# A change to a kernel

A Trainium2 kernel in raw Bass. Each change is traced through the code before it is run; then its result is given, and at the end why.

## The inputs

From the reference program:

~~~python
D_MODEL = 1024
BATCH = 1
SEQ = 1024
DEPTH = 1
DEC_BATCH = 8
DEC_SEQ = 1
PAST_LEN = 8192
PAGE_SIZE = 128
D_MLSTM = D_MODEL // 2
N_HEADS = 4
DK = D_MLSTM // N_HEADS
DV = DK
CHUNK = 128
D_CONV = D_MODEL - D_MLSTM
CONV_W = 31
D_IN = 4 * D_MLSTM + 2 * N_HEADS + 2 * D_CONV
N_GROUPS = 4
EXP_PER_GROUP = 8
N_EXPERTS = N_GROUPS * EXP_PER_GROUP
TOP_K = 2
D_EXPERT = 256
EPS = 1e-6
kernel_name = "hymba_mlstm_conformer_hiermoe_step"
_drawn_inputs = setup_inputs
def setup_inputs(seed: int = 0) -> dict:
    key = jax.random.key(seed)
    ks = jax.random.split(key, 32)
    f32 = jnp.float32
    def nrm(k, shape, scale):
        return jax.random.normal(k, shape, f32) * scale
    return {
        "x_prompt": nrm(ks[0], (BATCH, SEQ, D_MODEL), 1.0),
        "x_sample": nrm(ks[1], (DEC_BATCH, DEC_SEQ, D_MODEL), 1.0),
        "c_prompt": nrm(ks[2], (BATCH, D_MODEL), 1.0),
        "c_sample": nrm(ks[3], (DEC_BATCH, D_MODEL), 1.0),
        "state_mlstm_C": nrm(ks[4], (DEPTH, DEC_BATCH, N_HEADS, DK, DV), 0.1),
        "state_mlstm_n": nrm(ks[5], (DEPTH, DEC_BATCH, N_HEADS, DK), 0.1),
        "state_mlstm_m": nrm(ks[6], (DEPTH, DEC_BATCH, N_HEADS), 1.0),
        "cache_conv": nrm(ks[7], (DEPTH, DEC_BATCH, CONV_W - 1, D_CONV), 0.5),
        "w_ada": nrm(ks[8], (DEPTH, D_MODEL, 6 * D_MODEL), 0.5 * D_MODEL ** -0.5),
        "b_ada": nrm(ks[9], (DEPTH, 6 * D_MODEL), 0.02),
        "norm1_g": 1.0 + nrm(ks[10], (DEPTH, D_MODEL), 0.05),
        "w_in": nrm(ks[11], (DEPTH, D_MODEL, D_IN), D_MODEL ** -0.5),
        "b_igate": nrm(ks[12], (DEPTH, N_HEADS), 0.1),
        "b_fgate": 3.0 + nrm(ks[13], (DEPTH, N_HEADS), 0.5),
        "mh_norm_g": 1.0 + nrm(ks[14], (DEPTH, N_HEADS, DV), 0.05),
        "w_dw": nrm(ks[15], (DEPTH, CONV_W, 1, D_CONV), CONV_W ** -0.5),
        "b_dw": nrm(ks[16], (DEPTH, D_CONV), 0.02),
        "conv_ln_g": 1.0 + nrm(ks[17], (DEPTH, D_CONV), 0.05),
        "conv_ln_b": nrm(ks[18], (DEPTH, D_CONV), 0.02),
        "w_out": nrm(ks[19], (DEPTH, D_MODEL, D_MODEL), D_MODEL ** -0.5),
        "norm2_g": 1.0 + nrm(ks[20], (DEPTH, D_MODEL), 0.05),
        "w_grp_router": nrm(ks[21], (DEPTH, D_MODEL, N_GROUPS), D_MODEL ** -0.5),
        "b_grp_router": nrm(ks[22], (DEPTH, N_GROUPS), 0.01),
        "w_exp_router": nrm(ks[23], (DEPTH, D_MODEL, N_EXPERTS), D_MODEL ** -0.5),
        "b_exp_router": nrm(ks[24], (DEPTH, N_EXPERTS), 0.01),
        "w_gate": nrm(ks[25], (DEPTH, N_EXPERTS, D_MODEL, D_EXPERT), D_MODEL ** -0.5),
        "w_up": nrm(ks[26], (DEPTH, N_EXPERTS, D_MODEL, D_EXPERT), D_MODEL ** -0.5),
        "w_down": nrm(ks[27], (DEPTH, N_EXPERTS, D_EXPERT, D_MODEL), D_EXPERT ** -0.5),
        "final_g": 1.0 + nrm(ks[28], (D_MODEL,), 0.05),
    }
def setup_inputs(seed=0):
    import zlib
    import numpy as np
    out = dict(_drawn_inputs(seed))
    spreads = {}
    factors = {'mh_norm_g': 5.838,
     'b_dw': 6.632,
     'conv_ln_g': 6.049,
     'conv_ln_b': 8.0,
     'norm2_g': 3.067,
     'b_grp_router': 8.0,
     'b_exp_router': 8.0}
    for name, (base, spread) in spreads.items():
        noise = np.random.default_rng([zlib.crc32(name.encode()), seed]).standard_normal(out[name].shape)
        drawn = base * np.exp(spread * noise) if base else spread * noise
        out[name] = __import__('jax').numpy.asarray(drawn.astype(out[name].dtype))
    for name, factor in factors.items():
        out[name] = (out[name] * factor).astype(out[name].dtype)
    return out
~~~

## The kernel

This version passes the check below. Parts that the changes do not touch are left out, as marked.

~~~python
from contextlib import ExitStack
import concourse.bass as bass
from concourse import mybir
F32 = mybir.dt.float32
F32R = mybir.dt.float32r
BF16 = mybir.dt.bfloat16
I32 = mybir.dt.int32
ALU = mybir.AluOpType
ACT = mybir.ActivationFunctionType
AXX = mybir.AxisListType.X
P = 128
D = 1024
KD = D // P
T = 1024
NC_ = T // P
S = 8
NT = NC_ + 1
NTOK = T + S
TW = NTOK // 3
H = 4
DH = 128
CB = 4
CW = 31
PAD = CW - 1
ZW = PAD + T + S
SC = PAD + T
# ... lines 27 to 31 left out
U0, GB0, Q0, K0, V0, O0 = 0, 4, 8, 12, 16, 20
NZ = 24
VA = DH + 2
NG, EPG, NE, FE = 4, 8, 32, 256
NR = NG + NE
NOV = (2 * NTOK) // P
NOTOK = 4095
# ... lines 39 to 44 stand in the diff
NAG = 6 * D // AG
# ... lines 46 to 60 stand in the diff
STEP = {name: (engine, n + 1) for engine, names in STEPS.items() for n, name in enumerate(names.split())}
class Chain:
    def __init__(self, eng, sem):
        self.eng, self.sem, self.n, self.base = eng, sem, 0, None
# ... lines 65 to 71 left out
    def last(self, ins):
        self.n += 1
        ins.then_inc(self.sem, 1)
        return ins
    def wait(self):
        self.eng.wait_ge(self.sem, self.value())
def build(nc, x_prompt, x_sample, c_prompt, c_sample, C0, n0, m0, cache, w_ada, b_ada, norm1_g, w_in,
# ... lines 79 to 83 left out
    rows = [P] * NC_ + [S]
    x2_dram = nc.dram_tensor("x2_scratch", (NTOK, D), F32, kind="Internal").ap()
    h2_dram = nc.dram_tensor("h2_scratch", (NTOK, D), F32, kind="Internal").ap()
    list_dram = nc.dram_tensor("token_list", (P * MT, 1), I32, kind="Internal").ap()
    ye_dram = nc.dram_tensor("expert_results", (2 * NTOK, D), F32, kind="Internal").ap()
    with ExitStack() as ctx:
        sems = {}
        def sem(name):
            if name not in sems:
                sems[name] = ctx.enter_context(nc.semaphore(name))
            return sems[name]
        def step(name):
            return sem("steps_" + STEP[name][0])
        def after(name):
            return STEP[name][1]
# ... lines 99 to 101 left out
        def mark():
            marks_used[0] += 1
            return marks[0:1, marks_used[0] - 1:marks_used[0]]
        def sb(scope, name, shape, dt=F32):
            return scope.enter_context(nc.sbuf_tensor(name, shape, dt))
        def both(scope, raw, lo, shape):
            place = ExitStack()
            first = sb(place, raw, shape)
# ... lines 110 to 112 left out
        ps = ctx.enter_context(nc.psum_tensor("ps", [P, 8, 512], F32))
        marks = sb(ctx, "marks", [1, 64])
        rowmask = sb(ctx, "rowmask", [P, 1])
        ident = sb(ctx, "ident", [P, P])
        ones = sb(ctx, "ones", [P, P])
# ... lines 118 to 121 left out
        vT = sb(ctx, "vT", [P, NV])
        wdT = sb(ctx, "wdT", [P, CB, CW])
# ... lines 124 to 128 left out
        ssq = sb(ctx, "ssq", [P, 2, 2])
# ... lines 130 to 162 left out
        rows_ = sb(stG, "rows", [68, T])
# ... lines 164 to 187 left out
        utail = sb(st1, "utail", [PAD, CB * P])
        usam = sb(st1, "usam", [S, CB * P])
# ... lines 190 to 203 left out
        crow = sb(stL, "crow", [4 * PAD, 2, CB * P])
        crstd = sb(stL, "crstd", [P, NTOK])
        cT = sb(stL, "cT", [P, CB, S, CW])
        cprod = sb(stL, "cprod", [P, CB, S, CW])
# ... lines 208 to 213 left out
        fgb = sb(ctx, "fgb", [P, D])
# ... lines 215 to 244 left out
        thi = sb(st2, "thi", [P, 2, P], F32R)
        tlo = sb(st2, "tlo", [P, 2, P], F32R)
# ... lines 247 to 254 stand in the diff
        C0_CONV = 4 * H * DH + 2 * H
        SPLITS = NZ // 4
        CROUNDS = 2
        GROUND = 3
        def u_at(blk, w, n):
            return z[:, U0 + blk, w:w + n]
        def store_tile(sp, i):
            t = i
            sp.wait_ge(sem("x2_ready"), i + 1)
            sp.dma_start(x2_dram[t * P:t * P + rows[t], :], x2[0:rows[t], i % 2, :]).then_inc(sem(f"x2_out{i % 2}"), 16)
            sp.wait_ge(sem("h2_ready"), i + 1)
            sp.dma_start(h2_dram[t * P:t * P + rows[t], :], h2[0:rows[t], :]).then_inc(sem("h2_out"), 16)
        def bc(ap, n):
# ... lines 268 to 274 stand in the diff
            return z[0:S, U0 + i, 0:D]
        def on_all(h, n):
            return ident[0:n, h:h + 1].broadcast_to([n, P])
        def gate_rows(dve, chain):
            dve.wait_ge(sem("gates_ready"), 2)
            dve.wait_ge(step("softplus_ready"), after("softplus_ready"))
# ... lines 281 to 298 left out
            chain(dve.tensor_tensor(srow[:, 1, :], gf[:, T:NTOK], m0t[:, :], ALU.add))
            chain(dve.tensor_tensor(mrow[:, T:NTOK], srow[:, 1, :], gi[:, T:NTOK], ALU.max))
            chain.last(dve.tensor_tensor(srow[:, 1, :], srow[:, 1, :], mrow[:, T:NTOK], ALU.subtract))
            chain.last(dve.tensor_tensor(srow[:, 0, :], gi[:, T:NTOK], mrow[:, T:NTOK], ALU.subtract))
            chain.last(dve.tensor_scalar(srow[:, 2, :], mrow[:, T:NTOK], -1.0, None, ALU.mult))
            chain.wait()
            dve.memset(mark(), 0.0).then_inc(step("rows_in"), 1)
        def act_rest(act, chain):
# ... lines 307 to 317 stand in the diff
                                          bias=epst[:, :], scale=1.0 / (CB * P)))
                chain(act.activation(crstd[:, T:NTOK], ps[:, 5, 0:S], ACT.Ln, bias=epst[:, :], scale=1.0 / (CB * P)))
                act.activation(crstd[:, :], crstd[:, :], ACT.Exp, scale=-0.5).then_inc(step("crstd_ready"), 1)
            def conv_swish():
                act.wait_ge(step("conv_scaled"), after("conv_scaled"))
                for b in range(CB):
                    chain.last(act.activation(z[:, GB0 + b, PAD:ZW], z[:, GB0 + b, PAD:ZW], ACT.Silu,
                                              scale=vT[:, VLG + b:VLG + b + 1], bias=vT[:, VLB + b:VLB + b + 1]))
# ... lines 326 to 333 left out
            def sample_stage(c):
                if c == 0:
                    act.wait_ge(step("vtok_ps"), after("vtok_ps"))
                    act.activation(vtok[:, :], ps[0:S, 1, :], ACT.Copy).then_inc(step("vtok_ready"), 1)
                if c == 2:
                    act.wait_ge(step("nnew_ps"), after("nnew_ps"))
                    act.activation(ntok[:, :], ps[0:S * H, 1, 128:128 + DH], ACT.Copy).then_inc(step("nnew_ready"), 1)
                if c in (2, 3):
                    act.wait_ge(step("qc_ps"), after("qc_ps"))
# ... lines 343 to 346 left out
                if c == 3:
                    act.wait_ge(step("svar_ps"), after("svar_ps"))
                    chain(act.activation(sm[:, 8, :], ps[:, 0, 384:416], ACT.Ln, bias=epst[:, :], scale=1.0 / DH))
                    act.activation(sm[:, 8, :], sm[:, 8, :], ACT.Exp, scale=-0.5).then_inc(step("srstd_ready"), 1)
# ... lines 351 to 353 left out
            def tile_stats(i, n):
# ... lines 355 to 358 left out
                act.activation(ssq[0:n, b, 1:2], ssq[0:n, b, 1:2], ACT.Exp, scale=-0.5).then_inc(sem("rs2_ready"), 1)
# ... lines 360 to 366 left out
            for c in range(NC_):
# ... lines 368 to 373 left out
                act.wait_ge(sem("v_ps"), c + 1)
                if c:
# ... lines 376 to 381 stand in the diff
                for h in range(H):
                    act.activation(n2s[:, h, :], ps[:, h // 2, (h % 2) * VA:(h % 2) * VA + VA], ACT.Copy,
# ... lines 384 to 405 left out
        def dve_rest(dve, chain):
            def signal(name):
                chain.wait()
                dve.memset(mark(), 0.0).then_inc(step(name) if name in STEP else sem(name), 1)
            dve.wait_ge(step("rowsT_ps"), after("rowsT_ps"))
            for g in range(2):
                chain.last(dve.tensor_copy(rowsT[:, 4 * g:4 * g + 4, :],
                                           ps[:, 6 + g, 0:4 * 72].rearrange("p (c r) -> p c r", c=4)[:, :, 0:68]))
            chain.last(dve.tensor_copy(dec[:, :, :], ps[:, 6, 300:300 + H * NC_].rearrange("p (h c) -> p h c", h=H)))
# ... lines 415 to 451 stand in the diff
                                        crstd[:, :].rearrange("p (o n) -> p o n", o=1).broadcast_to([P, CB, NTOK]), ALU.mult))
                signal("conv_scaled")
            def sample_stage(c):
                q, k, v = (z[:, o:o + H, SC:ZW] for o in (Q0, K0, V0))
                w_, ai, em = (sB[:, :, f, :] for f in range(3))
                if c == 0:
                    dve.wait_ge(step("n0T_ps"), after("n0T_ps"))
# ... lines 459 to 467 left out
                if c == 1:
                    dve.wait_ge(step("qc_ps"), after("qc_ps"))
# ... lines 470 to 483 left out
                if c == 2:
                    dve.wait_ge(step("smean_ps"), after("smean_ps"))
# ... lines 486 to 489 left out
                if c == 4:
                    dve.wait_ge(step("srstd_ready"), after("srstd_ready"))
# ... lines 492 to 531 left out
            for c in range(NC_):
# ... lines 533 to 537 left out
                                         in1=wx[:, :, :], op0=ALU.mult, op1=ALU.mult).then_inc(sem("sT_ready"), 1)
                dve.wait_ge(sem("k_ps"), c + 1)
                if c:
# ... lines 541 to 546 stand in the diff
                dve.wait_ge(sem("n2_ready"), 4 * (c + 1))
                dve.tensor_tensor(num[:, :, :].rearrange("p (a h) d -> p a h d", a=2),
                                  ps[:, 4:6, 0:2 * VA].rearrange("p a (h d) -> p a h d", h=2),
                                  n2s[:, :, :].rearrange("p (a h) d -> p a h d", a=2), ALU.add).then_inc(sem("num_ready"), 1)
                dve.wait_ge(sem("kv_ps"), c + 1)
                for h in range(H):
                    dve.scalar_tensor_tensor(out=caug[:, h, :], in0=caug[:, h, :], scalar=dec[:, h, c:c + 1],
                                             in1=ps[:, 2 + h // 2, (h % 2) * VA:(h % 2) * VA + VA],
                                             op0=ALU.mult, op1=ALU.add).then_inc(sem("caug_ready"), 1)
# ... lines 556 to 566 left out
                chain.wait()
# ... lines 568 to 582 left out
                dve.tensor_tensor(featT[:, c % 2, :, :], ps[:, 4, :].rearrange("p (h t) -> p h t", h=H),
                                  z[:, O0:O0 + H, PAD + c * P:PAD + (c + 1) * P], ALU.mult).then_inc(sem("feat_ready"), 1)
                if c:
                    tile_x2(c - 1, P)
            dve.wait_ge(sem("caug_ready"), 1 + H * NC_)
            dve.memset(mark(), 0.0).then_inc(step("mlstm_done"), 1)
            tile_h2(NC_ - 2, P)
            tile_logits(NC_ - 2, P)
            for i, n in ((NC_ - 1, P), (NC_, S)):
                tile_x2(i, n)
                tile_h2(i, n)
# ... lines 594 to 622 stand in the diff
                        pe.wait_ge(sem("bcv_ready"), 3 * k + i)
                    for q in range(KD):
                        if k == 0:
                            out = ps[:, BB[0] + q // 4, (q % 4) * P:(q % 4 + 1) * P]
                            lhs = src[:, at + q, 0:1].broadcast_to([P, P])
                        else:
                            out, lhs = ps[0:S, BB[1] + q // 4, (q % 4) * P:(q % 4 + 1) * P], src[:, at + q, 1:9]
                        mm = pe.matmul(out, lhs, ident[:, :], start=True, stop=True)
                    mm.then_inc(sem("bcv_ps"), 1)
            def sample_stage(c):
                pe.wait_ge(sem("n2_ready"), 4 * (c + 1))
                if c == 0:
                    pe.wait_ge(sem("n0_in"), 16)
                    pe.transpose(ps[:, 0, 0:S * H], ntok[:, :], ident[0:S * H, 0:S * H]).then_inc(step("n0T_ps"), 1)
                    for h in range(H):
                        mm = pe.transpose(ps[0:S, 1, h * DH:(h + 1) * DH], z[:, V0 + h, SC:ZW], ident[:, :])
                    mm.then_inc(step("vtok_ps"), 1)
                if c == 1:
# ... lines 641 to 646 left out
                    mm.then_inc(step("qc_ps"), 1)
                if c == 2:
                    pe.transpose(ps[0:S * H, 1, 128:128 + DH], sm[:, 11, :], ident[:, :]).then_inc(step("nnew_ps"), 1)
                    pe.matmul(ps[:, 0, 320:352], ones[:, :], sm[:, 6, :], start=True, stop=True).then_inc(step("smean_ps"), 1)
                if c == 3:
                    pe.matmul(ps[:, 0, 384:416], ones[:, :], sm[:, 7, :], start=True, stop=True).then_inc(step("svar_ps"), 1)
                if c in (3, 4, 5, 6):
                    for b in (2 * c - 6, 2 * c - 5):
                        if c == 3:
                            pe.wait_ge(step("srstd_ready"), after("srstd_ready"))
# ... lines 657 to 660 left out
            sample_read = {0: (once("vtok_ready"), once("snew_ready")), 1: (once("sh_ready"),),
                           2: (once("nnew_ready"), once("ssq_ready")), 3: ((sem("cnew_ready"), 2 * H),),
                           4: ((sem("cnew_ready"), 4 * H),), 5: ((sem("cnew_ready"), 6 * H),),
                           6: ((sem("cnew_ready"), 8 * H),)}
            def out_proj(i, n):
                if i < NC_:
                    pe.wait_ge(sem("feat_ready"), i + 1)
                if i == 0:
                    pe.wait_ge(sem("wout_in"), 16)
                    pe.wait_ge(step("conv_done"), after("conv_done"))
                if i == NC_:
                    pe.wait_ge(step("feats_ready"), after("feats_ready"))
# ... lines 673 to 689 left out
            def router(i, n):
# ... lines 691 to 694 left out
                    pe.wait_ge(sem("logit_ready"), i)
                if i == 0:
                    pe.wait_ge(sem("wr_in"), 64)
# ... lines 698 to 704 stand in the diff
                    for reader, count in sample_read[c - 1]:
                        pe.wait_ge(reader, count)
                    pe.wait_ge(sem("n2_ready"), 4 * c)
                    pe.wait_ge(sem("caug_ready"), 1 + H * c)
# ... lines 709 to 717 left out
                for h in range(H):
                    mm = pe.transpose(ps[:, 3, h * P:(h + 1) * P], z[:, V0 + h, tok], ident[:, :])
                mm.then_inc(sem("v_ps"), 1)
                for h in range(H):
# ... lines 722 to 734 stand in the diff
                    if c >= 3:
                        pe.wait_ge(sem("logit_ready"), c - 2)
                else:
                    pe.wait_ge(step("crstd_ready"), after("crstd_ready"))
# ... lines 739 to 786 left out
        def moe_loads(sp):
# ... lines 788 to 790 left out
            sp.dma_start(fgb[:, :], final_g.rearrange("(o n) -> o n", o=1).broadcast_to([P, D])).then_inc(sem("fg_in"), 16)
# ... lines 792 to 801 left out
            sp.wait_ge(step("nov_ready"), after("nov_ready"))
            np_ = sp.value_load(nov[0:1, 0:1], min_val=0, max_val=NOV // 2)
            further(0, 0, NE - 1)
            with sp.Fori(PAIRS, PAIRS + NOV // 2) as r:
                with sp.If(np_ + PAIRS > r):
                    for b in range(2):
# ... lines 808 to 824 stand in the diff
        def y_out(sp, t):
            sp.wait_ge(sem("of_ready"), t + 1)
            sp.dma_start(y_d[t], of[0:rows[t], t % 2, :]).then_inc(sem(f"y_out{t % 2}"), 16)
        def moe_pool(pool, chain):
            pool.wait_ge(step("lists_zero"), after("lists_zero"))
            pool.dma_start(list_dram.rearrange("(p m) o -> p (m o)", p=P), lists[:, :]).then_inc(sem("list_init"), 16)
            pool.wait_ge(step("stage1_over"), after("stage1_over"))
# ... lines 832 to 834 left out
            pool.wait_ge(step("sidx_ready"), after("sidx_ready"))
            for t in range(NT):
                for c in range(2):
                    pool.indirect_dma_start(
                        out=list_dram, out_offset=bass.IndirectOffsetOnAxis(ap=sidx[0:rows[t], c, t:t + 1], axis=0),
                        in_=tokid[0:rows[t], c, t:t + 1], in_offset=None).then_inc(sem("list_done"), 16)
            pool.wait_ge(sem("list_done"), 16 * 2 * NT)
            pool.dma_start(lists[:, :], list_dram.rearrange("(p m) o -> p (m o)", p=P)).then_inc(sem("lists_in"), 16)
            def gather(e, b, free):
# ... lines 844 to 847 left out
                pool.tensor_tensor(passed[0:1, 0:1], ones[0:1, 0:1], ones[0:1, 0:1], ALU.add).then_inc(sem("gcur_ready"), 1)
# ... lines 849 to 852 left out
            def scatter(e, b, free):
# ... lines 854 to 858 left out
                pool.tensor_tensor(passed[0:1, 1:2], ones[0:1, 0:1], ones[0:1, 0:1], ALU.add).then_inc(sem("scur_ready"), 1)
# ... lines 860 to 868 left out
            pool.wait_ge(step("glists_ready"), after("glists_ready"))
# ... lines 870 to 886 left out
            pool.wait_ge(step("nov_ready"), after("nov_ready"))
# ... lines 888 to 893 left out
        def moe_act(act, chain):
            act.wait_ge(step("gmax_ready"), after("gmax_ready"))
            act.activation(gb_[:, :, :], gb_[:, :, :], ACT.Exp).then_inc(step("gexp_ready"), 1)
            act.wait_ge(step("ediff_ready"), after("ediff_ready"))
            act.activation(r9[:, 5, :], r9[:, 5, :], ACT.Exp).then_inc(step("eexp_ready"), 1)
            def e_hi(e, b, landed, free):
# ... lines 900 to 902 left out
                act.activation(ehi[:, b, :, :], eraw[:, b, :, :], ACT.Copy).then_inc(sem("ehi_ready"), 1)
            def d_hi(e, b, free):
                if free is not None:
                    act.wait_ge(sem("down_ps"), free)
                act.activation(dhi[:, b, :, :], draw[:, b, :, :], ACT.Copy).then_inc(sem("ehi_ready"), 1)
# ... lines 908 to 918 left out
            def y_copy(e, b, free):
# ... lines 920 to 922 left out
                act.activation(ysb[:, b, 0:512], ps[:, 4 + 2 * b, :], ACT.Copy).then_inc(sem("y_sb"), 1)
# ... lines 924 to 947 left out
            act.wait_ge(step("nov_ready"), after("nov_ready"))
# ... lines 949 to 954 left out
            act.wait_ge(step("experts_done"), after("experts_done"))
            act.preload_act_table_set(LNEXP)
            for t in range(NT):
                b, m = t % 2, rows[t]
# ... lines 959 to 965 stand in the diff
            def signal(name):
                chain.wait()
                dve.memset(mark(), 0.0).then_inc(step(name) if name in STEP else sem(name), 1)
            def by9(ap, n):
                return ap.rearrange("p (t o) -> p t o", o=1).broadcast_to([P, NT, n])
            def cols(ap, n):
                return ap.rearrange("p (o n) -> p o n", o=1).broadcast_to([P, NT, n])
# ... lines 973 to 996 left out
            chain.wait()
# ... lines 998 to 1003 left out
            dve.wait_ge(step("gexp_ready"), after("gexp_ready"))
            chain(dve.tensor_reduce(r9[:, 3, :], gb_[:, :, :], AXX, ALU.add))
            dve.wait_ge(step("eexp_ready"), after("eexp_ready"))
# ... lines 1007 to 1013 left out
            dve.wait_ge(step("rank_ps"), after("rank_ps"))
# ... lines 1015 to 1022 left out
            chain.wait()
            chain(dve.tensor_reduce(ov[:, 0, :], thr[:, :, :], AXX, ALU.add))
            chain.last(dve.memset(ov[:, 3, :], 0.0))
            chain.wait()
# ... lines 1027 to 1048 left out
            chain.wait()
# ... lines 1050 to 1057 left out
            dve.tensor_scalar(glists[:, :], lists[:, :], 1, None, ALU.logical_shift_right).then_inc(step("glists_ready"), 1)
# ... lines 1059 to 1071 left out
            def y_copy(e, b, free):
# ... lines 1073 to 1075 left out
                dve.tensor_copy(ysb[:, b, 512:D], ps[:, 5 + 2 * b, :]).then_inc(sem("y_sb"), 1)
# ... lines 1077 to 1097 left out
            for b in range(2):
                dve.wait_ge(sem(f"ye_out{b}"), np_ * 16 + 16 * PAIRS)
                dve.wait_ge(sem(f"xg_in{b}"), np_ * 16 + 16 * (PAIRS + 1))
# ... lines 1101 to 1118 stand in the diff
            pe.matmul(ps[:, 1, 0:NT * NE], ustrict[:, :], m, start=True, stop=True)
            pe.matmul(ps[:, 0, 0:NT * NE], ones[:, :], m, start=True, stop=True).then_inc(step("rank_ps"), 1)
            def x_transpose(e, b, landed):
                pe.wait_ge(sem(f"xg_in{b}"), landed)
                pe.wait_ge(sem("xlo_ready"), e)
                for k in range(KD):
                    mm = pe.transpose(ps[:, k // 4, (k % 4) * P:(k % 4 + 1) * P], xg[:, b, k * P:(k + 1) * P], ident[:, :])
# ... lines 1126 to 1175 left out
            pe.wait_ge(step("nov_ready"), after("nov_ready"))
# ... lines 1177 to 1214 left out
                sp.wait_ge(sem("z_done"), m * 4 + 2 * u)
# ... lines 1216 to 1233 left out
            sp.wait_ge(sem("z_done"), NZ + 2)
# ... lines 1235 to 1242 left out
            sp.wait_ge(sem("tails_ready"), 2)
# ... lines 1244 to 1318 left out
        def _(act):
# ... lines 1320 to 1343 left out
                act.wait_ge(sem("z_done"), j + 1)
                act.activation(whi[:, v, :, :], wraw[:, u, :, v * P:(v + 1) * P], ACT.Copy)\
                   .then_inc(sem("whi_ready"), 1)
            def evac(j, v):
                act.wait_ge(sem("z_done"), j + 3)
                act.activation(z[:, bass.ds(j, 1), PAD:ZW].rearrange("p o (c n) -> p (o c) n", c=3),
                               ps[:, 3 * v:3 * v + 3, 0:TW], ACT.Copy).then_inc(sem("z_evac"), 1)
# ... lines 1351 to 1356 left out
            for _ in range(2):
                act.activation(mark(), epst[0:1, 0:1], ACT.Copy).then_inc(sem("z_evac"), 1)
            hi(0, 0, 0, 16)
            mod_rows(0)
            for k in range(KD):
                act.wait_ge(sem("hf_ready"), k + 1)
                act.activation(hhi[:, k, :], hf[:, k, :], ACT.Copy).then_inc(sem("hhi_done"), 1)
# ... lines 1364 to 1367 left out
            act.wait_ge(sem("z_evac"), 2 + 4 * CROUNDS)
            for b in range(CB):
                act.activation(z[:, GB0 + b, PAD:ZW], z[:, GB0 + b, PAD:ZW], ACT.Sigmoid).then_inc(sem("sig_gb"), 1)
# ... lines 1371 to 1376 left out
            act.wait_ge(step("gates_ps"), after("gates_ps"))
# ... lines 1378 to 1382 left out
            act.activation(mark(), epst[0:1, 0:1], ACT.Copy).then_inc(sem("gates_ready"), 1)
# ... lines 1384 to 1386 left out
            act.activation(gt[:, :], gt[:, :], ACT.Ln, bias=ones[0:H, 0:1]).then_inc(step("softplus_ready"), 1)
            split_rounds(GROUND, GROUND + 1)
            act.wait_ge(step("rows_in"), after("rows_in"))
# ... lines 1390 to 1392 left out
            chain.wait()
            act.activation(mark(), epst[0:1, 0:1], ACT.Copy).then_inc(step("srow_ready"), 1)
            act.wait_ge(step("rowsT_ps"), after("rowsT_ps"))
            act.wait_ge(sem("m_out"), 32)
            split_rounds(GROUND + 1, SPLITS - 1)
            for q in range(3):
                n, m = q + 1, SPLITS - 1
# ... lines 1400 to 1409 stand in the diff
            chain = Chain(dve, sem("dve_chain"))
            dve.memset(modr[:, :], 0.0).then_inc(step("modr_zero"), 1)
            dve.memset(epst[:, :], EPS).then_inc(step("dve_consts"), 1)
            dve.memset(lists[:, :], NOTOK).then_inc(step("lists_zero"), 1)
            chain(dve.memset(rowmask[:, :], 0.0))
            chain.last(dve.memset(rowmask[0:S, :], 1.0))
            dve.wait_ge(step("c9T_ps"), after("c9T_ps"))
            dve.tensor_copy(c9T[:, :, :], ps[:, 4, 0:16 * KD].rearrange("p (k r) -> p k r", k=KD)[:, :, 0:9])\
               .then_inc(step("c9T_ready"), 1)
            dve.wait_ge(step("vT_ps"), after("vT_ps"))
# ... lines 1420 to 1448 left out
            chain.wait()
# ... lines 1450 to 1465 left out
            dve.wait_ge(sem("z_evac"), 2 + 4 * CROUNDS)
            chain.last(dve.memset(z[:, U0:U0 + CB, 0:PAD], 0.0))
            dve.wait_ge(sem("sig_gb"), CB)
            chain(dve.tensor_tensor(z[:, U0:U0 + CB, PAD:ZW], z[:, U0:U0 + CB, PAD:ZW], z[:, GB0:GB0 + CB, PAD:ZW], ALU.mult))
            dve.memset(mark(), 0.0).then_inc(step("u_ready"), 1)
# ... lines 1471 to 1473 left out
            def taps(first, end):
                chain.wait()
                with dve.Fori(first, end) as w:
                    for b in range(CB):
                        dve.wait_ge(sem("conv_taps"), w * CB + (b + 1 - CB))
                        dve.scalar_tensor_tensor(
                            out=z[:, GB0 + b, PAD:SC], in0=z[:, U0 + b, bass.ds(w, T)], scalar=wdT[:, b, bass.ds(w, 1)],
                            in1=z[:, GB0 + b, PAD:SC], op0=ALU.mult, op1=ALU.add).then_inc(sem("conv_taps"), 1)
            taps(1, TAPS1)
            modulation(2)
            norm_factor(A2, 4 * KD, MB + KD)
# ... lines 1485 to 1490 stand in the diff
            pe.wait_ge(sem("consts"), 5)
            for _ in range(2):
                pe.matmul(ps[0:1, 6, 0:1], ones[0:1, 0:1], ones[0:1, 0:1], start=True, stop=True)\
                  .then_inc(sem("z_done"), 1)
            pe.wait_ge(step("csilu"), after("csilu"))
            for k in range(KD):
                mm = pe.transpose(ps[:, 4, 16 * k:16 * k + 9], c9[:, k * P:(k + 1) * P], ident[0:9, 0:9])
            mm.then_inc(step("c9T_ps"), 1)
# ... lines 1499 to 1502 left out
            mm.then_inc(step("vT_ps"), 1)
            pe.wait_ge(step("c9T_ready"), after("c9T_ready"))
# ... lines 1505 to 1529 left out
            def products(whi_k, wlo_k, bank, n, lo_waits):
                for k in range(KD):
                    for i, (w, h) in enumerate(((whi_k, hhi), (wlo_k, hhi), (whi_k, hlo))):
                        first, last = k == 0 and i == 0, k == KD - 1 and i == 2
# ... lines 1534 to 1540 left out
            def project(j, u, v):
                pe.wait_ge(sem("whi_ready"), j + 1)
                pe.wait_ge(sem("wlo_ready"), j + 1)
                pe.wait_ge(sem("z_evac"), j + 1)
                products(lambda k: whi[:, v, k, :], lambda k: wlo[:, u, k, v * P:(v + 1) * P], 3 * v, P, (u, v) == (0, 0))\
                    .then_inc(sem("z_done"), 1)
# ... lines 1547 to 1561 left out
            pe.wait_ge(sem("z_evac"), 4 * GROUND + 1)
# ... lines 1563 to 1606 left out
~~~

## The check

Each version is built for the chip and then run in the instruction-level simulator with its race detector on. The run must end, and the outputs must be finite and agree with the reference within bounds. A version can fail by a data race, a semaphore race, a deadlock, NaN or inf, wrong values, a read of memory that it has not written, or a refusal by the build. The simulator fills memory that was never written with NaN and refuses most reads of bytes that still belong to an earlier tile.

## Change 1, to the kernel above

~~~diff
--- before.py
+++ after.py
@@ -39,6 +39,7 @@
 MT = NE + NOV + 2
 BIG = 1.0e30
 LNEXP = "natural_log_exp_and_others"
+FB = 4
 NV = 80
 VM, VB, VLG, VLB = 64, 68, 72, 76
 AG = 2048
@@ -46,15 +47,16 @@
 MB = 6 * D // P
 STEPS = {
     "PE": (
-        "c9T_ps vT_ps gates_ps rowsT_ps cT_ps tails_ps mean_ps sumsq_ps n0T_ps vtok_ps qc_ps nnew_ps "
-        "smean_ps svar_ps rank_ps"),
+        "c9T_ps vT_ps gates_ps rowsT_ps mean_ps cT_ps tails_ps cmean_ps sumsq_ps n0T_ps vtok_ps "
+        "qc_ps nnew_ps smean_ps svar_ps rank_ps"),
     "DVE": (
-        "modr_zero dve_consts lists_zero c9T_ready u_ready rows_in sB_ready conv_sum centred "
-        "conv_scaled snew_ready sh_ready ssq_ready feats_ready mlstm_done stage1_over gmax_ready "
-        "ediff_ready mask_ready sidx_ready nov_ready glists_ready experts_go experts_done"),
+        "modr_zero dve_consts lists_zero c9T_ready u_ready rows_in csum_ready sB_ready centred "
+        "conv_sum centred_s conv_scaled snew_ready sh_ready ssq_ready feats_ready mlstm_done "
+        "stage1_over gmax_ready ediff_ready mask_ready sidx_ready nov_ready glists_ready experts_go "
+        "experts_done"),
     "ACT": (
-        "csilu softplus_ready srow_ready squares crstd_ready vtok_ready conv_done nnew_ready "
-        "srstd_ready gexp_ready eexp_ready"),
+        "csilu softplus_ready srow_ready crstd_ready vtok_ready conv_done nnew_ready srstd_ready "
+        "gexp_ready eexp_ready"),
     "POOL": (
         "gate_zeroed iota_ready"),
 }
@@ -247,8 +249,8 @@
         ysb = sb(st2, "ysb", [P, 2, D])
         st2.close()
         st3 = ExitStack()
-        y12 = sb(st3, "y12", [P, 2, 2, D])
-        xf = sb(st3, "xf", [P, 2, D])
+        y12 = sb(st3, "y12", [P, FB, 2, D])
+        xf = sb(st3, "xf", [P, FB, D])
         of = sb(st3, "of", [P, 2, D])
         st3.close()
         w_in_v = w_in.rearrange("(k p) n -> p k n", p=P)
@@ -268,7 +270,7 @@
             return ap.broadcast_to([P, H, n])
         def hb(ap):
             return ap.rearrange("p (h b) -> p h b", h=H)
-        TAILS, MEAN, YB, BB = 4, 6, 6, (6, 0)
+        TAILS, MEAN, YB, BB = 6, 6, 6, (6, 0)
         def c0(b, h):
             return z[:, U0 + b // 2, ((b % 2) * H + h) * DH:((b % 2) * H + h + 1) * DH]
         def bcs(i):
@@ -307,11 +309,16 @@
             def signal(name):
                 chain.wait()
                 act.activation(mark(), epst[0:1, 0:1], ACT.Copy).then_inc(step(name) if name in STEP else sem(name), 1)
-            act.wait_ge(step("tails_ps"), after("tails_ps"))
-            act.activation(utail[:, :], ps[0:PAD, TAILS, :], ACT.Copy).then_inc(sem("tails_ready"), 1)
-            act.activation(usam[:, :], ps[0:S, TAILS + 1, :], ACT.Copy).then_inc(sem("tails_ready"), 1)
-            act.wait_ge(step("centred"), after("centred"))
-            act.activation(z[:, U0:U0 + CB, PAD:ZW], z[:, GB0:GB0 + CB, PAD:ZW], ACT.Square).then_inc(step("squares"), 1)
+            def conv_squares():
+                act.wait_ge(step("tails_ps"), after("tails_ps"))
+                act.activation(utail[:, :], ps[0:PAD, TAILS, :], ACT.Copy).then_inc(sem("tails_ready"), 1)
+                act.activation(usam[:, :], ps[0:S, TAILS + 1, :], ACT.Copy).then_inc(sem("tails_ready"), 1)
+                act.activation(z[:, U0:U0 + CB, PAD:SC], z[:, GB0:GB0 + CB, PAD:SC], ACT.Square).then_inc(sem("squares"), 1)
+                act.wait_ge(step("centred_s"), after("centred_s"))
+                act.activation(z[:, U0:U0 + CB, SC:ZW], z[:, GB0:GB0 + CB, SC:ZW], ACT.Square).then_inc(sem("squares"), 1)
+                for b in range(H):
+                    act.activation(z[:, O0 + b, PAD:ZW], z[:, O0 + b, PAD:ZW], ACT.Sigmoid).then_inc(sem("sig_o"), 1)
+                act.preload_act_table_set(LNEXP)
             def conv_rstd():
                 act.wait_ge(step("sumsq_ps"), after("sumsq_ps"))
                 chain.last(act.activation(crstd[:, 0:T], ps[:, MEAN:MEAN + 2, :].rearrange("p b n -> p (b n)"), ACT.Ln,
@@ -376,6 +383,8 @@
                     act.wait_ge(sem("kv_ps"), c)
                 act.activation(vaug[:, :, 0:DH], ps[:, 3, :].rearrange("p (h d) -> p h d", h=H), ACT.Copy)\
                    .then_inc(sem("vaug_ready"), 1)
+                if c == 0:
+                    conv_squares()
                 act.wait_ge(sem("n2_ps"), c + 1)
                 if c:
                     act.wait_ge(sem("num_ready"), c)
@@ -415,37 +424,41 @@
             chain.last(dve.tensor_copy(sB[:, :, :, :], ps[:, 7, 300:300 + H * 3 * S].rearrange("p (h f b) -> p h f b", h=H, f=3)))
             signal("sB_ready")
             zc = z[:, GB0:GB0 + CB, :]
-            dve.wait_ge(step("cT_ps"), after("cT_ps"))
-            for g in range(2):
-                chain.last(dve.tensor_copy(
-                    cT[:, :, 4 * g:4 * g + 4, 0:PAD],
-                    ps[:, 2 + g, 0:4 * 4 * PAD].rearrange("p (k b w) -> p k b w", k=CB, b=4)))
-            chain(dve.tensor_copy(cT[:, :, :, PAD], z[:, U0:U0 + CB, SC:ZW]))
-            for b in range(CB):
-                chain.last(dve.tensor_tensor(cprod[:, b, :, :], cT[:, b, :, :],
-                                             wdT[:, b:b + 1, :].broadcast_to([P, S, CW]), ALU.mult))
-            chain.wait()
-            chain(dve.tensor_reduce(zc[:, :, SC:ZW], cprod[:, :, :, :], AXX, ALU.add))
-            chain(dve.tensor_tensor(zc[:, :, SC:ZW], zc[:, :, SC:ZW],
-                                    vT[:, VB:VB + CB].rearrange("p (b o) -> p b o", o=1).broadcast_to([P, CB, S]), ALU.add))
-            signal("conv_sum")
+            def centre(a, b, src):
+                return dve.scalar_tensor_tensor(
+                    out=zc[:, :, a:b], in0=src.rearrange("p (o n) -> p o n", o=1).broadcast_to([P, CB, b - a]),
+                    scalar=-1.0 / (CB * P), in1=zc[:, :, a:b], op0=ALU.mult, op1=ALU.add)
             dve.wait_ge(step("mean_ps"), after("mean_ps"))
-            for k in range(3):
-                a, b = (PAD + 512 * k, PAD + 512 * (k + 1)) if k < 2 else (SC, ZW)
-                src = ps[:, MEAN + k, :] if k < 2 else ps[:, 5, 0:S]
-                n = b - a
-                chain.last(dve.scalar_tensor_tensor(
-                    out=zc[:, :, a:b], in0=src.rearrange("p (o n) -> p o n", o=1).broadcast_to([P, CB, n]),
-                    scalar=-1.0 / (CB * P), in1=zc[:, :, a:b], op0=ALU.mult, op1=ALU.add))
+            for k in range(2):
+                chain.last(centre(PAD + 512 * k, PAD + 512 * (k + 1), ps[:, MEAN + k, :]))
             signal("centred")
-            dve.wait_ge(sem("sig_o"), H)
-            for h in range(H):
-                chain.last(dve.tensor_scalar(z[:, O0 + h, PAD:ZW], z[:, O0 + h, PAD:ZW], vT[:, VM + h:VM + h + 1],
-                                             None, ALU.mult))
             chain.last(dve.memset(caug[:, :, :], 0.0))
             chain.last(dve.memset(vaug[:, :, DH:DH + 1], 1.0))
             chain.last(dve.memset(vaug[:, :, DH + 1:VA], 0.0))
             signal("caug_ready")
+            def sample_conv():
+                dve.wait_ge(step("cT_ps"), after("cT_ps"))
+                for g in range(2):
+                    chain.last(dve.tensor_copy(
+                        cT[:, :, 4 * g:4 * g + 4, 0:PAD],
+                        ps[:, 4 + g, 0:4 * 4 * PAD].rearrange("p (k b w) -> p k b w", k=CB, b=4)))
+                chain(dve.tensor_copy(cT[:, :, :, PAD], z[:, U0:U0 + CB, SC:ZW]))
+                for b in range(CB):
+                    chain.last(dve.tensor_tensor(cprod[:, b, :, :], cT[:, b, :, :],
+                                                 wdT[:, b:b + 1, :].broadcast_to([P, S, CW]), ALU.mult))
+                chain.wait()
+                chain(dve.tensor_reduce(zc[:, :, SC:ZW], cprod[:, :, :, :], AXX, ALU.add))
+                chain(dve.tensor_tensor(zc[:, :, SC:ZW], zc[:, :, SC:ZW],
+                                        vT[:, VB:VB + CB].rearrange("p (b o) -> p b o", o=1).broadcast_to([P, CB, S]), ALU.add))
+                signal("conv_sum")
+                dve.wait_ge(step("cmean_ps"), after("cmean_ps"))
+                chain(centre(SC, ZW, ps[:, 5, 0:S]))
+                signal("centred_s")
+                dve.wait_ge(sem("sig_o"), H)
+                for h in range(H):
+                    chain.last(dve.tensor_scalar(z[:, O0 + h, PAD:ZW], z[:, O0 + h, PAD:ZW], vT[:, VM + h:VM + h + 1],
+                                                 None, ALU.mult))
+                chain.wait()
             def conv_scale():
                 dve.wait_ge(step("crstd_ready"), after("crstd_ready"))
                 chain(dve.tensor_tensor(zc[:, :, PAD:ZW], zc[:, :, PAD:ZW],
@@ -541,6 +554,8 @@
                     dve.wait_ge(sem("kv_ps"), c)
                 dve.scalar_tensor_tensor(out=kw[:, :, :], in0=ps[:, 2, :].rearrange("p (h t) -> p h t", h=H), scalar=QK,
                                          in1=bc(wx[:, :, P - 1:P], DH), op0=ALU.mult, op1=ALU.mult).then_inc(sem("kw_ready"), 1)
+                if c == 0:
+                    sample_conv()
                 if c >= 2:
                     tile_h2(c - 2, P)
                 dve.wait_ge(sem("num_ps"), c + 1)
@@ -594,29 +609,35 @@
                 tile_logits(i, n)
             moe_dve(dve, chain)
         def pe_rest(pe):
-            pe.wait_ge(sem("crow_in"), 16)
+            pe.wait_ge(step("csum_ready"), after("csum_ready"))
+            pe.wait_ge(step("sB_ready"), after("sB_ready"))
+            for k in range(2):
+                mm = pe.matmul(ps[:, MEAN + k, :], ones[:, :], z[:, U0, 512 * k:512 * (k + 1)], start=True, stop=True)
+            mm.then_inc(step("mean_ps"), 1)
             pe.wait_ge(sem("z_evac"), NZ + 2)
-            pe.wait_ge(step("u_ready"), after("u_ready"))
-            pe.wait_ge(step("sB_ready"), after("sB_ready"))
-            for g in range(2):
+            def conv_turns():
+                pe.wait_ge(sem("crow_in"), 16)
+                for g in range(2):
+                    for b in range(CB):
+                        mm = pe.transpose(ps[:, 4 + g, b * 4 * PAD:(b + 1) * 4 * PAD], crow[:, g, b * P:(b + 1) * P],
+                                          ident[0:4 * PAD, 0:4 * PAD])
+                mm.then_inc(step("cT_ps"), 1)
+                pe.wait_ge(step("centred"), after("centred"))
                 for b in range(CB):
-                    mm = pe.transpose(ps[:, 2 + g, b * 4 * PAD:(b + 1) * 4 * PAD], crow[:, g, b * P:(b + 1) * P],
-                                      ident[0:4 * PAD, 0:4 * PAD])
-            mm.then_inc(step("cT_ps"), 1)
-            for b in range(CB):
-                pe.transpose(ps[0:PAD, TAILS, b * P:(b + 1) * P], z[:, U0 + b, T:SC], ident[:, :])
-                mm = pe.transpose(ps[0:S, TAILS + 1, b * P:(b + 1) * P], z[:, U0 + b, SC:ZW], ident[:, :])
-            mm.then_inc(step("tails_ps"), 1)
-            def channel_sums(first, name):
-                for k in range(3):
-                    a, n = (PAD + 512 * k, 512) if k < 2 else (SC, S)
-                    out = ps[:, MEAN + k, :] if k < 2 else ps[:, 5, 0:S]
-                    for b in range(CB):
-                        mm = pe.matmul(out, ones[:, :], z[:, first + b, a:a + n], start=(b == 0), stop=(b == CB - 1))
-                mm.then_inc(step(name), 1)
-            pe.wait_ge(sem("tails_ready"), 2)
-            pe.wait_ge(step("conv_sum"), after("conv_sum"))
-            channel_sums(GB0, "mean_ps")
+                    pe.transpose(ps[0:PAD, TAILS, b * P:(b + 1) * P], z[:, U0 + b, T:SC], ident[:, :])
+                    mm = pe.transpose(ps[0:S, TAILS + 1, b * P:(b + 1) * P], z[:, U0 + b, SC:ZW], ident[:, :])
+                mm.then_inc(step("tails_ps"), 1)
+            def channel_sums(out, first, a, n):
+                for b in range(CB):
+                    mm = pe.matmul(out, ones[:, :], z[:, first + b, a:a + n], start=(b == 0), stop=(b == CB - 1))
+                return mm
+            def conv_sums():
+                pe.wait_ge(step("conv_sum"), after("conv_sum"))
+                channel_sums(ps[:, 5, 0:S], GB0, SC, S).then_inc(step("cmean_ps"), 1)
+                pe.wait_ge(sem("squares"), 2)
+                for k in range(2):
+                    channel_sums(ps[:, MEAN + k, :], U0, PAD + 512 * k, 512)
+                channel_sums(ps[:, 5, 0:S], U0, SC, S).then_inc(step("sumsq_ps"), 1)
             def broadcasts(k):
                 for i, (src, at) in enumerate(((modT, 2 * KD), (A2, 0), (modT, 3 * KD))):
                     if i:
@@ -698,7 +719,6 @@
                 for k in range(KD):
                     mm = pe.matmul(ps[0:n, 5, 0:NR], h2T[:, k, 0:n], wr[:, k, :], start=(k == 0), stop=(k == KD - 1))
                 mm.then_inc(sem("lg_ps"), 1)
-            pe.wait_ge(sem("caug_ready"), 1)
             for c in range(NC_):
                 tok = slice(PAD + c * P, PAD + (c + 1) * P)
                 if c:
@@ -722,13 +742,15 @@
                     mm = pe.transpose(ps[:, 2, h * P:(h + 1) * P], z[:, K0 + h, tok], ident[:, :])
                 mm.then_inc(sem("k_ps"), 1)
                 if c == 0:
-                    pe.wait_ge(step("squares"), after("squares"))
-                    channel_sums(U0, "sumsq_ps")
+                    conv_turns()
                 pe.wait_ge(sem("sT_ready"), c + 1)
+                pe.wait_ge(sem("caug_ready"), 1 + H * c)
                 for h in range(H):
                     mm = pe.matmul(ps[:, h // 2, (h % 2) * VA:(h % 2) * VA + VA], z[:, Q0 + h, tok], caug[:, h, :],
                                    start=True, stop=True)
                 mm.then_inc(sem("n2_ps"), 1)
+                if c == 0:
+                    conv_sums()
                 pe.wait_ge(sem("vaug_ready"), c + 1)
                 if c:
                     pe.wait_ge(sem("feat_ready"), c)
@@ -808,17 +830,17 @@
                         further(r * 2 + (b + 1 - NE), 1 - b, r * 2 + b)
             sp.wait_ge(step("experts_done"), after("experts_done"))
             sp.wait_ge(sem("x2_out0"), 16 * 5)
-            for t in range(NT):
-                b, m = t % 2, rows[t]
-                if t >= 2:
-                    sp.wait_ge(sem(f"y_out{b}"), 16 * (t // 2))
-                sp.dma_start(xf[0:m, b, :], x2_dram[t * P:t * P + m, :]).then_inc(sem(f"xf_in{b}"), 16)
-                sp.dma_start(y12[0:m, b, :, :].rearrange("p c n -> p (c n)"),
-                             ye_dram[2 * t * P:2 * (t * P + m), :].rearrange("(t c) n -> t (c n)", c=2))\
-                  .then_inc(sem(f"y12_in{b}"), 16)
-                if t >= 1:
-                    y_out(sp, t - 1)
-            y_out(sp, NT - 1)
+            for t in range(NT + FB - 1):
+                if t < NT:
+                    b, m = t % FB, rows[t]
+                    if t >= FB:
+                        sp.wait_ge(sem("of_ready"), t - FB + 1)
+                    sp.dma_start(xf[0:m, b, :], x2_dram[t * P:t * P + m, :]).then_inc(sem(f"xf_in{b}"), 16)
+                    sp.dma_start(y12[0:m, b, :, :].rearrange("p c n -> p (c n)"),
+                                 ye_dram[2 * t * P:2 * (t * P + m), :].rearrange("(t c) n -> t (c n)", c=2))\
+                      .then_inc(sem(f"y12_in{b}"), 16)
+                if t >= FB - 1:
+                    y_out(sp, t - FB + 1)
             for s, v in (("out_done", 16 * 4), ("m_out", 32), ("c_out", 64), ("state_out", 32), ("x2_out1", 16 * 4),
                          ("h2_out", 16 * NT), ("y_out0", 16 * 5), ("y_out1", 16 * 4)):
                 sp.wait_ge(sem(s), v)
@@ -959,7 +981,7 @@
                 act.wait_ge(sem("xsum_ready"), t + 1)
                 if t >= 2:
                     act.wait_ge(sem(f"y_out{b}"), 16 * (t // 2))
-                chain(act.activation(of[0:m, b, :], xf[0:m, b, :], ACT.Square, accum_out=ssq[0:m, b, 0:1]))
+                chain(act.activation(of[0:m, b, :], xf[0:m, t % FB, :], ACT.Square, accum_out=ssq[0:m, b, 0:1]))
                 chain(act.activation(ssq[0:m, b, 1:2], ssq[0:m, b, 0:1], ACT.Ln, bias=epst[0:m, :], scale=1.0 / D))
                 act.activation(ssq[0:m, b, 1:2], ssq[0:m, b, 1:2], ACT.Exp, scale=-0.5).then_inc(sem("rf_ready"), 1)
         def moe_dve(dve, chain):
@@ -1101,18 +1123,23 @@
             dve.memset(mark(), 0.0).then_inc(step("experts_done"), 1)
             dve.wait_ge(sem("g2b_ready"), 2)
             dve.wait_ge(sem("fg_in"), 16)
+            def scaled(t):
+                m, b = rows[t], t % 2
+                dve.wait_ge(sem("rf_ready"), t + 1)
+                dve.scalar_tensor_tensor(out=of[0:m, b, :], in0=xf[0:m, t % FB, :], scalar=ssq[0:m, b, 1:2], in1=fgb[0:m, :],
+                                         op0=ALU.mult, op1=ALU.mult).then_inc(sem("of_ready"), 1)
             for t in range(NT):
-                b, m = t % 2, rows[t]
-                dve.wait_ge(sem(f"y12_in{b}"), 16 * (t // 2 + 1))
+                b, m = t % FB, rows[t]
+                dve.wait_ge(sem(f"y12_in{b}"), 16 * (t // FB + 1))
                 ya, yb = y12[0:m, b, 0, :], y12[0:m, b, 1, :]
                 chain(dve.tensor_scalar(ya, ya, wts[0:m, 0, t:t + 1], None, ALU.mult))
                 chain(dve.scalar_tensor_tensor(out=ya, in0=yb, scalar=wts[0:m, 1, t:t + 1], in1=ya, op0=ALU.mult, op1=ALU.add))
                 chain(dve.tensor_tensor(ya, ya, g2b[0:m, t // NC_, :], ALU.mult))
-                dve.wait_ge(sem(f"xf_in{b}"), 16 * (t // 2 + 1))
+                dve.wait_ge(sem(f"xf_in{b}"), 16 * (t // FB + 1))
                 dve.tensor_tensor(xf[0:m, b, :], xf[0:m, b, :], ya, ALU.add).then_inc(sem("xsum_ready"), 1)
-                dve.wait_ge(sem("rf_ready"), t + 1)
-                dve.scalar_tensor_tensor(out=of[0:m, b, :], in0=xf[0:m, b, :], scalar=ssq[0:m, b, 1:2], in1=fgb[0:m, :],
-                                         op0=ALU.mult, op1=ALU.mult).then_inc(sem("of_ready"), 1)
+                if t:
+                    scaled(t - 1)
+            scaled(NT - 1)
         def moe_pe(pe):
             pe.wait_ge(step("mask_ready"), after("mask_ready"))
             m = em_[:, :, :].rearrange("p t e -> p (t e)")
@@ -1400,10 +1427,6 @@
                 hi(m * 4 + n, n // 2, n % 2, 16 * (m + 1))
                 evac(m * 4 + q, q % 2)
             evac(NZ - 1, 1)
-            act.wait_ge(sem("z_evac"), NZ + 2)
-            for b in range(H):
-                act.activation(z[:, O0 + b, PAD:ZW], z[:, O0 + b, PAD:ZW], ACT.Sigmoid).then_inc(sem("sig_o"), 1)
-            act.preload_act_table_set(LNEXP)
             act_rest(act, chain)
         @block.vector
         def _(dve):
@@ -1485,6 +1508,11 @@
             gate_rows(dve, chain)
             taps(TAPS1, CW)
             dve.wait_ge(sem("conv_taps"), CB * CW)
+            csum = z[:, U0, 0:T]
+            chain(dve.tensor_tensor(csum, z[:, GB0, PAD:SC], z[:, GB0 + 1, PAD:SC], ALU.add))
+            chain(dve.tensor_tensor(csum, csum, z[:, GB0 + 2, PAD:SC], ALU.add))
+            chain(dve.tensor_tensor(csum, csum, z[:, GB0 + 3, PAD:SC], ALU.add))
+            dve.memset(mark(), 0.0).then_inc(step("csum_ready"), 1)
             dve_rest(dve, chain)
         @block.tensor
         def _(pe):
~~~

### Trace

1. Hunks in order.
- `FB = 4` is new. STEPS is re-ordered: PE gains `cmean_ps`, DVE gains `csum_ready` and `centred_s`, ACT loses `squares`.
- `y12` and `xf` go to FB slots.
- `TAILS` moves from 4 to 6, so tails use banks 6 and 7.
- ACT: tails copies and Squares become `conv_squares`, called at c == 0 after vaug. The O sigmoids move there too.
- DVE: prompt centring now comes first, and the sample part becomes `sample_conv`, called at c == 0 after kw. cT is read from banks 4 and 5.
- PE: the prompt mean comes from `csum`, before the `z_evac` wait. `conv_turns` and `conv_sums` run inside c == 0. The `caug_ready` wait moves to n2.
- The final loop on SP, ACT and DVE is pipelined over FB slots. Main ACT loses its `z_evac` wait and sigmoids. DVE writes `csum` into `z[:, U0, 0:T]`.

2. Does each step number match its issue order?
- DVE: `csum_ready` comes after the taps, then `sB_ready` and `centred`. `sample_conv` then gives `conv_sum` and `centred_s`. All follow the list.
- PE: `mean_ps`, then `conv_turns` (`cT_ps`, `tails_ps`), then `conv_sums` (`cmean_ps`, `sumsq_ps`). `n0T_ps` needs n2_ready and comes later.
- ACT: `squares` becomes a plain semaphore incremented twice, and PE waits for 2.
The numbers agree. The placing of `conv_scale` is in left-out lines.

3. Does `csum` destroy live data? It covers columns 0..1023 of block U0. Tails read T:SC = 1024..1053 and samples 1054..1061, both untouched. The taps read U0, and DVE first does `dve.wait_ge(sem("conv_taps"), CB * CW)`, so they are finished. Each add goes through `chain(...)`, whose body is left out; the u_ready code uses the same form before its mark. PE sums columns 512k..512k+511 of `csum`, which are tokens of `PAD + 512 * k`, the span `centre` changes with `ps[:, MEAN + k, :]`. Token alignment is right. The partition sum by `ones` over four added blocks equals the old four accumulated matmuls.

4. Does the mean write banks 6 and 7 too early? DVE's reads there (`rowsT`, `dec`, `sB`) end before `signal("sB_ready")`, which PE waits for. Projections use `ps[:, 3 * v:3 * v + 3]`, banks 0 to 5, so a running evacuation does not touch 6 or 7. `mean_ps` now precedes the `z_evac` wait, so caug and vaug are cleared earlier. If those share bytes with projection weights, PE has already completed its projections: the Trainium skill's TensorE page states that matmuls complete in program order. The exact placing is in left-out lines.

5. Banks 4 and 5 at c == 0. Might cT overwrite the scores before DVE reads them? The score lines are left out, but n2 into banks 0 and 1 waits for `sT_ready` although it uses only q and caug, which fits scores living in 0 or 1. k is in bank 2 and v in bank 3, so cT had to leave them. The last evacuation of bank 5 is covered by `z_evac >= NZ + 2`. DVE reads cT, then `signal("conv_sum")`; PE waits for it before `cmean_ps` into bank 5. DVE reads that, then `centred_s`; ACT's second Square follows, and PE writes bank 5 only at `squares >= 2`. The num matmuls follow the `crstd_ready` branch that guards bank 5. Reuse is ordered.

6. Banks 6 and 7: DVE centring reads, `centred`, PE tails, ACT copies to utail and usam, PE sumsq. The last edge no longer uses `tails_ready` on PE; it uses `squares >= 2`. Are the copies surely done? Both are earlier on the ACT queue, which the Trainium skill's PSUM page calls strict FIFO. Two Squares follow, the first over 4 × 1024 elements, and before the second ACT waits for `centred_s`. PE can act only after that second Square completes. A detector that grants no completion order within ACT could object, since only SP waits for `tails_ready`; this remains a mild doubt rather than a fault.

7. Squares against U0: ACT overwrites PAD:SC after `tails_ps`, which follows both the `csum` matmul and the tail transposes on PE. SC:ZW is overwritten after `centred_s`, which follows DVE's copy into `cT[:, :, :, PAD]`. GB0 is read after prompt centring, because PE waits for `centred` before the tails. The O sigmoids follow `tails_ps`, hence `z_evac >= NZ + 2`, so the removed ACT wait is replaced.

8. Is there a cycle at c == 0?
- PE: scores, v, k, then `conv_turns` needs `crow_in` and `centred`, both earlier work. In the passing order `tails_ready` depended on `crow_in`, so SP must issue that load before its `tails_ready` wait.
- DVE: sT, kw, `cT_ps`, `conv_sum`, then waits for `cmean_ps`.
- PE: n2 needs sT and `caug_ready >= 1`, signalled before DVE's loop; then `cmean_ps`.
- DVE: `centred_s`, then waits for `sig_o`.
- ACT: vaug, tails, Square, `centred_s`, Square, four sigmoids, then `n2_ps`.
- PE: `squares` reaches 2, then sums, then `vaug_ready`, already given.
Every wait has an earlier source. `conv_rstd` must be called after vaug; its call is in left-out lines.

9. Moved `caug_ready` wait: for c == 0 the value is 1, and n2 is the first reader of caug. vaug's ones and zeros are written before the same signal, and ACT writes only 0:DH, so PE has them before its vaug matmuls.

10. Final loop, NT = 9, SP runs 0..11.
- t = 0..3 load slots 0..3; at t = 3 `y_out(0)` waits `of_ready >= 1`.
- t = 4 reloads slot 0 after `of_ready >= 1`: `scaled(0)` done. `scaled(0)` needed `rf_ready` 1, hence `xsum_ready` 1, so the read of y12 slot 0 is over too.
- t = 8 waits for 5; DVE waits 16 × (8 // 4 + 1) = 48 for slot 0, loads 0, 4, 8.
- t = 9..11 only store 6, 7, 8.
`of` and `ssq` stay at two slots. ACT at t = 2 waits `y_out0 >= 16`, the store of tile 0, after `scaled(0)` read ssq slot 0. For ACT at t, `y_out(t - 2)` is issued at SP trip t + 1, which needs `scaled(t - 2)` from DVE trip t - 1. Nothing there needs ACT t, so the pipeline moves. Final counts 5 and 4 stores per parity are unchanged.

11. Space: st3 per partition is 32 + 16 + 8 = 56 KiB against 32. It reuses st2's place, behind `experts_done`. st2's total and late loads are left out, so no sum can be formed.

12. Operands: `centre` takes one PSUM input and one SBUF input on VectorE; all start at partition 0. Sigmoid followed by `preload_act_table_set(LNEXP)` restores the set before the later Ln and Exp. The Exp of trip 0 may come before that preload; the ScalarE page says the compiler's back end loads a set for each activation needing it.

13. Weighing: no certain fault appears. The riskiest new access is PE's sumsq into banks 6 and 7 over the tails just read by ACT, closed by `pe.wait_ge(sem("squares"), 2)` with ACT's queue order. Behind it stand the left-out call of `conv_rstd` and the larger st3 overlay. The forecast is a pass, with a data race as the main alternative.

Verdict before the run: it passes the check (chance of passing: 75 in 100).

### Result

The version passed the check.

## Why change 1 passed

A near version failed with a data race:

~~~text
PsumBankConflict: PSUM bank conflict (core 0): PE WRITE(ps) and the earlier Activation READ(ps) both use PSUM bank 0, partitions 0-31, and nothing orders them: the earlier instruction is Activation instruction #113 and engine PE is only synchronized with Activation instructions through #112.
Prior Instruction I-1212 : ACT Activation wait:S[z_done]>=25 out=[dt.float32@z_set+23394:[[25488, 128], [1, 1032]]] in=[dt.float32@ps_set:[[4096, 128], [512, 3], [1, 344]], 0, 1, 0] func=ActivationFunctionType.Copy  update:S[z_evac]++1
[cut]
~~~

From that version to this one:

~~~diff
--- before.py
+++ after.py
@@ -615,4 +615,5 @@
                 mm = pe.matmul(ps[:, MEAN + k, :], ones[:, :], z[:, U0, 512 * k:512 * (k + 1)], start=True, stop=True)
             mm.then_inc(step("mean_ps"), 1)
+            pe.wait_ge(sem("z_evac"), NZ + 2)
             def conv_turns():
                 pe.wait_ge(sem("crow_in"), 16)
~~~

The tightest place is PE's entry into the c == 0 trip. Projection blocks pass through `ps[:, 3 * v:3 * v + 3, 0:TW]`, banks 0 to 2 or 3 to 5, and ACT copies them out in `evac`. The mean matmuls may run before the last evacuation because they write banks 6 and 7. The c == 0 trip after them reuses banks 0 to 5 as well, so `pe.wait_ge(sem("z_evac"), NZ + 2)` must come first.

The near version lacks only that line. The message names the ACT read: it waits for z_done 25, covers three banks from offset 0, and writes offset 23394 = 22 × 1062 + 30, so it is the evacuation of block 22. PE's last projection, block 23, waits `pe.wait_ge(sem("z_evac"), j + 1)` = 24. Two initial increments plus blocks 0 to 21 meet that. The same projection waits `whi_ready` 24, given by `hi` for block 23, which ACT issues just before the evacuation of block 22; this fits synchronisation through #112 but not #113. The PE write into bank 0 is cut from the message; likely it is an early write of the c == 0 trip.

With the wait at 26, blocks 22 and 23 are both out. The rule, two engines on one PSUM bank and the same partitions with nothing ordering them, is the message's. The Trainium skill's PSUM page makes the same bank × quadrant a hardware collision; whether these two would meet on a chip is not run.

The trace in hindsight. Step 5 came nearest the deciding line with "The last evacuation of bank 5 is covered by" the `z_evac` wait, and step 7 used the same wait for the O sigmoids. Neither applied it to banks 0 to 2, where the near version broke (its message names bank 0); the closing step ranked the sumsq write into banks 6 and 7 instead.

The pass settles, for this checker, step 6's doubt about ACT's queue order, step 8's placing of `conv_rstd`, and step 11's larger overlay. Steps 2, 4, 5, 8 and 11 rested partly on left-out lines: the place of `conv_scale`, the caug overlay, the score banks, the `conv_rstd` call and the st2 total.

To carry over. When work is moved ahead of a wait that ended an earlier PSUM phase, list every bank the following instructions write and check that the last evacuations of that phase, not just the last one a producer already waited for, are covered.
